# A change to a kernel

A Trainium2 kernel in Tile. Each change is traced through the code before it is run; then its result is given, and at the end why.

## The inputs

From the reference program:

~~~python
D_MODEL = 1024
BATCH = 1
SEQ = 1024
DEPTH = 1
GRID_W = 64
D_MIX = 2 * D_MODEL
SSM_HEADS = 16
SSM_HEAD_DIM = 64
D_SSM = SSM_HEADS * SSM_HEAD_DIM
SSM_GROUPS = 2
HEADS_PER_GROUP = SSM_HEADS // SSM_GROUPS
D_STATE = 128
D_CONV = 5
CHUNK = 128
CONV_DIM = D_SSM + 2 * SSM_GROUPS * D_STATE
NA_HEADS = 16
NA_HEAD_DIM = 64
D_NA = NA_HEADS * NA_HEAD_DIM
NA_MAX_ROWS = 8
NA_COLS = 16
D_FF = 4 * D_MODEL
PROJ_DIM = D_SSM + CONV_DIM + 2 * SSM_HEADS + 3 * D_NA
EPS = 1e-5
kernel_name = "hymba_ssd_natten_sqrelu_block"
_drawn_inputs = setup_inputs
def setup_inputs(seed: int = 0) -> dict:
    key = jax.random.key(seed)
    ks = jax.random.split(key, 20)
    f32 = jnp.float32
    L = DEPTH
    nrm = lambda k, shape, s: jax.random.normal(k, shape, f32) * s
    dt0 = jnp.exp(jax.random.uniform(ks[4], (L, 2, SSM_HEADS), f32, np.log(1e-3), np.log(1e-1)))
    dt_bias = dt0 + jnp.log(-jnp.expm1(-dt0))
    a_log = jnp.log(jax.random.uniform(ks[5], (L, 2, SSM_HEADS), f32, 1.0, 16.0))
    return {
        "x": jax.random.normal(ks[0], (BATCH, SEQ, D_MODEL), f32),
        "norm_mix_w": 1.0 + nrm(ks[1], (L, D_MODEL), 0.02),
        "w_in": nrm(ks[2], (L, D_MODEL, PROJ_DIM), D_MODEL ** -0.5),
        "conv_w": nrm(ks[3], (L, D_CONV, CONV_DIM), D_CONV ** -0.5),
        "conv_b": nrm(ks[6], (L, CONV_DIM), 0.02),
        "dt_bias_fwd": dt_bias[:, 0],
        "dt_bias_bwd": dt_bias[:, 1],
        "a_log_fwd": a_log[:, 0],
        "a_log_bwd": a_log[:, 1],
        "d_skip": 1.0 + nrm(ks[7], (L, SSM_HEADS), 0.02),
        "ssm_norm_w": 1.0 + nrm(ks[8], (L, D_SSM), 0.02),
        "q_norm_w": 1.0 + nrm(ks[9], (L, NA_HEAD_DIM), 0.02),
        "k_norm_w": 1.0 + nrm(ks[10], (L, NA_HEAD_DIM), 0.02),
        "rel_pos_bias": nrm(ks[11], (L, NA_HEADS, 2 * NA_MAX_ROWS - 1, 2 * NA_COLS - 1), 0.1),
        "w_out": nrm(ks[12], (L, D_MIX, D_MODEL), D_MIX ** -0.5),
        "norm_mlp_w": 1.0 + nrm(ks[13], (L, D_MODEL), 0.02),
        "w_mlp_in": nrm(ks[14], (L, D_MODEL, D_FF), D_MODEL ** -0.5),
        "w_mlp_out": nrm(ks[15], (L, D_FF, D_MODEL), D_FF ** -0.5),
    }
def setup_inputs(seed=0):
    import zlib
    import numpy as np
    out = dict(_drawn_inputs(seed))
    spreads = {}
    factors = {'norm_mix_w': 2.885,
     'conv_b': 2.881,
     'd_skip': 8.0,
     'ssm_norm_w': 5.012,
     'q_norm_w': 8.0,
     'k_norm_w': 8.0,
     'rel_pos_bias': 6.867,
     'norm_mlp_w': 3.349}
    for name, (base, spread) in spreads.items():
        noise = np.random.default_rng([zlib.crc32(name.encode()), seed]).standard_normal(out[name].shape)
        drawn = base * np.exp(spread * noise) if base else spread * noise
        out[name] = __import__('jax').numpy.asarray(drawn.astype(out[name].dtype))
    for name, factor in factors.items():
        out[name] = (out[name] * factor).astype(out[name].dtype)
    return out
~~~

## The kernel

This version passes the check below. Parts that the changes do not touch are left out, as marked.

~~~python
from contextlib import ExitStack
from functools import partial
import numpy as np
import concourse.bass as bass
import concourse.tile as tile
from concourse import mybir
from concourse._compat import with_exitstack
F32 = mybir.dt.float32
F32R = mybir.dt.float32r
BF16 = mybir.dt.bfloat16
I32 = mybir.dt.int32
AF = mybir.ActivationFunctionType
# ... lines 13 to 15 left out
P = 128
T = 1024
D = 1024
NT = T // P
KD = D // P
PROJ = 5664
OFF_Z, OFF_X, OFF_DT, OFF_Q, OFF_K, OFF_V = 0, 1024, 2560, 2592, 3616, 4640
# ... lines 23 to 25 left out
HD = 64
def shape_constants():
    i = np.arange(P)
    ident = np.eye(P, dtype=np.float32)
# ... lines 30 to 33 left out
    lmask = (i[None, :] < i[:, None]).astype(np.int32)
    qi, qj = i // 8, i % 8
    r0 = np.clip(qi - 4, 0, 8)
# ... lines 37 to 46 left out
    return cst, lmask, np.concatenate(parts, axis=1)
# ... lines 48 to 73 left out
):
    nc = tc.nc
    mul, add, sub = ALU.mult, ALU.add, ALU.subtract
    cp = ctx.enter_context(tc.tile_pool(name="cp", bufs=1))
    wp = ctx.enter_context(tc.tile_pool(name="wp", bufs=1))
    ps = ctx.enter_context(tc.tile_pool(name="ps", bufs=1, space=PSUM))
    dr = ctx.enter_context(tc.tile_pool(name="dr", bufs=1, space=DRAM))
    phase = {}
    def enter_phase(ph, i, mm, extra):
        phase["ps"] = ph.enter_context(
            tc.tile_pool(name=f"ps{i}", bufs=1, space=PSUM, reuse_waits="tile")
# ... lines 85 to 94 left out
    def ps_mm(name="mm"):
        return phase["ps"].tile([P, 512], F32, tag="mm", name=name, bufs=phase["mm"])
    def ps_tp(name="tp"):
        return ps.tile([P, 512], F32, tag="tp", name=name, bufs=2)
    def ps_s(name="s"):
        return ps.tile([P, 512], F32, tag="s", name=name, bufs=2)
    def ps_v(name="v"):
        return phase["ps"].tile([P, 512], F32, tag="v", name=name, bufs=phase["v"])
    q_dr = dr.tile([8, 4, HD, T], F32, name="q_dr")
    k_dr = dr.tile([2, 2, 4, P, T], F32, name="k_dr")
    v_dr = dr.tile([NT, P, 16, 2, HD], F32, name="v_dr")
    sz_dr = dr.tile([NT, P, D], F32, name="sz_dr")
    xs_dr = dr.tile([NT, P, D], F32, name="xs_dr")
    seg_dr = dr.tile([2, NT, P, 2, 512], F32, name="seg_dr")
    sb_dr = dr.tile([2, NT, P, 512], F32, name="sb_dr")
# ... lines 110 to 112 left out
    cum_dr = dr.tile([2, P, P], F32, name="cum_dr")
    t2_dr = dr.tile([16, 16, 8, 384], F32, name="t2_dr")
    t1_dr = dr.tile([16, 8, 31, 24], F32, name="t1_dr")
    ident = cp.tile([P, P], F32, name="ident")
    half = cp.tile([P, 8], F32, name="half")
    nc.gpsimd.memset(half, -0.5)
    def load_w(view, lo_eng, n=1024):
# ... lines 120 to 123 left out
        raw = rpool.tile(
# ... lines 125 to 137 left out
    def load_w_nat(src, r0, nk, c0, lo_eng):
        tiles = []
        for k2 in range(nk // 2):
            v = src[r0 + 256 * k2 : r0 + 256 * (k2 + 1), c0 : c0 + 512]
            tiles.append(load_w(v.rearrange("(a p) f -> p a f", p=P), lo_eng))
        def get(k):
            hi, lo = tiles[k // 2]
            s = slice((k % 2) * 512, (k % 2) * 512 + 512)
            return hi[:, s], lo[:, s]
        return get
    def load_w_col(src, c0, n, lo_eng):
        v = src[:, c0 : c0 + n]
        hi, lo = load_w(v.rearrange("(k p) f -> p k f", p=P), lo_eng, KD * n)
        def get(k):
            s = slice(k * n, (k + 1) * n)
            return hi[:, s], lo[:, s]
        return get
    def mm3(pt, ah, al, bh, bl, first, last):
        nc.tensor.matmul(pt, lhsT=ah, rhs=bh, start=first, stop=False)
        nc.tensor.matmul(pt, lhsT=ah, rhs=bl, start=False, stop=False)
        return nc.tensor.matmul(pt, lhsT=al, rhs=bh, start=False, stop=last)
    def split_to(hl, src, eng):
        nc.scalar.activation(hl[0], src, AF.Copy)
        eng.tensor_tensor(hl[1], src, hl[0].bitcast(F32), op=sub)
    def split_from_psum(hi, lo, src, scalar=None):
        if scalar is None:
            top = nc.scalar.activation(hi, src, AF.Copy)
            nc.vector.tensor_tensor(lo, src, hi.bitcast(F32), op=sub)
        else:
            top = nc.scalar.activation(hi, src, AF.Copy, scale=scalar)
            nc.vector.scalar_tensor_tensor(
                lo, src, scalar, hi.bitcast(F32), op0=mul, op1=sub
            )
        return top
# ... lines 172 to 176 left out
    def inv_rms(pool, ss, n, width, tag):
        r = pool.tile([P, width], F32, tag=tag, name=tag, bufs=2)
        nc.gpsimd.tensor_scalar(r, ss, 1.0 / n, EPS, op0=mul, op1=add)
        nc.gpsimd.tensor_tensor(r, r, half[:, 0:width], op=ALU.pow)
        return r
    with ExitStack() as ph:
        enter_phase(ph, 1, 3, 1)
        hp = ph.enter_context(tc.tile_pool(name="hp", bufs=1))
        hTh = hp.tile([P, KD, T], F32R, name="hTh")
        hTl = hp.tile([P, KD, T], F32R, name="hTl")
        sp = ph.enter_context(tc.tile_pool(name="sp", bufs=1, side="right"))
        bT = sp.tile([P, 2, T], F32, name="bT")
        cT = sp.tile([P, 2, T], F32, name="cT")
        bNh = sp.tile([P, NT, 2, P], F32R, name="bNh")
        bNl = sp.tile([P, NT, 2, P], F32R, name="bNl")
        acum = sp.tile([P, 2, NT, 16], F32, name="acum")
        c1 = sp.tile([P, 2, NT, 16], F32, name="c1")
        e1 = sp.tile([P, 2, NT, 16], F32, name="e1")
        ed = sp.tile([P, 2, NT, 16], F32, name="ed")
        wd = sp.tile([P, 2, NT, 16], F32, name="wd")
        dt = sp.tile([P, 2, NT, 16], F32, name="dt")
        rcol = cp.tile([P, NT], F32, name="rcol")
        p1 = ExitStack()
        rp = p1.enter_context(tc.tile_pool(name="rp", bufs=1, side="right", reuse_waits="tile"))
        rrow = rp.tile([P, T], F32, name="rrow")
        with ExitStack() as p0:
            xp = p0.enter_context(tc.tile_pool(name="xp", bufs=8, side="right", reuse_waits="tile"))
            ssq = rp.tile([P, NT], F32, name="ssq")
            nrow = xp.tile([KD, P], F32, name="nrow", bufs=1)
            ncol = rp.tile([P, KD], F32, name="ncol")
            xb = x[0].rearrange("(i b j) d -> i b j d", b=8, j=8)
            xts = [xp.tile([P, D], F32, tag="xt", name="xt") for _ in range(NT)]
            early = {}
            def early_w(*fts):
                for ft in fts:
                    early[ft] = load_w_col(w_in[0], OFF_X + ft * P, P, nc.gpsimd)
            nc.sync.dma_start(ident, cst_d[:, 0:P])
            nc.sync.dma_start(nrow, norm_mix_w[0].rearrange("(k p) -> k p", p=P))
            for h in range(2):
                ts = range(4 * h, 4 * h + 4)
                for g in range(2):
                    s = slice(g * 512, (g + 1) * 512)
# ... lines 219 to 222 left out
                if h == 0:
# ... lines 224 to 226 left out
                    pn = ps_tp("pn")
                    nc.tensor.transpose(pn[:, 0:KD], nrow, ident[0:KD, 0:KD])
                    nc.vector.tensor_copy(ncol, pn[:, 0:KD])
                    early_w(9, 10, 11)
                for k in range(KD):
                    pt = (ps_tp, ps_s)[k % 2]("ptn")
                    for j, t in enumerate(ts):
                        nc.tensor.transpose(
                            pt[:, j * P : (j + 1) * P], xts[t][:, k * P : (k + 1) * P], ident
                        )
                    d = (slice(None), k, slice(h * 512, (h + 1) * 512))
                    top = split_from_psum(hTh[d], hTl[d], pt, ncol[:, k : k + 1])
                with tc.issue_after(top.ins):
                    for t in ts:
                        nc.scalar.activation(
                            xts[t], xts[t], AF.Square, accum_out=ssq[:, t : t + 1]
                        )
                s = slice(4 * h, 4 * h + 4)
                nc.gpsimd.tensor_scalar(rcol[:, s], ssq[:, s], 1.0 / D, EPS, op0=mul, op1=add)
                nc.gpsimd.tensor_tensor(rcol[:, s], rcol[:, s], half[:, s], op=ALU.pow)
                dg = rp.tile([P, 4, P], F32, tag="zs", name="dg", bufs=2)
                nc.vector.tensor_tensor(
                    dg,
                    ident.unsqueeze(1).broadcast_to([P, 4, P]),
                    rcol[:, s].unsqueeze(2).broadcast_to([P, 4, P]),
                    op=mul,
# ... lines 253 to 257 left out
        nc.sync.dma_start(prow[0:60, :], conv_w[0].rearrange("k (t p) -> (k t) p", p=P))
        nc.sync.dma_start(prow[60:72, :], conv_b[0].rearrange("(t p) -> t p", p=P))
        nc.sync.dma_start(prow[72:80, :], ssm_norm_w[0].rearrange("(t p) -> t p", p=P))
        for j in range(2):
            nc.sync.dma_start(prow[80:81, j * HD : (j + 1) * HD], q_norm_w)
            nc.sync.dma_start(prow[81:82, j * HD : (j + 1) * HD], k_norm_w)
        pp = ps_tp("pp")
        nc.tensor.transpose(pp[:, 0:82], prow, ident[0:82, 0:82])
        pcol = cp.tile([P, 82], F32, name="pcol")
        nc.vector.tensor_copy(pcol, pp[:, 0:82])
        nc.vector.tensor_scalar(
            pcol[:, 80:81], pcol[:, 80:81], HD**-0.5, None, op0=mul
        )
        lmask = sp.tile([P, P], I32, name="lmask")
        nc.sync.dma_start(lmask, lmask_d)
        dsk = sp.tile([P, 16], F32, name="dsk")
        nc.sync.dma_start(dsk, d_skip.partition_broadcast(P)[:, 0, :])
        def hb(v):
# ... lines 276 to 315 stand in the diff
                    wraw, w_in[0, :, OFF_DT : OFF_DT + 32].rearrange("(k p) f -> p k f", p=P)
                )
                wdt = qp.tile([P, KD, 2, 32], F32R, tag="xn", name="wdt")
                nc.scalar.activation(wdt[:, :, 0], wraw, AF.Copy)
                nc.gpsimd.tensor_tensor(
                    wdt[:, :, 1], wraw, wdt[:, :, 0].bitcast(F32), op=sub
                )
                dtT = qp.tile([P, T], F32, tag="acc", name="dtT")
                for h in range(2):
                    pt = ps_mm("pdt")
                    s = slice(h * 512, (h + 1) * 512)
                    for k in range(KD):
                        for i, ht in enumerate((hTh, hTl)):
                            nc.tensor.matmul(
                                pt[0:64],
                                lhsT=wdt[:, k].rearrange("p a f -> p (a f)"),
                                rhs=ht[:, k, s],
                                start=k + i == 0,
                                stop=k + i == KD,
# ... lines 335 to 337 left out
                    nc.vector.tensor_tensor(g, g, from_blocks(pt[32:64, :]), op=add)
                    nc.vector.tensor_tensor(g, g, from_blocks(rrow[0:32, s]), op=mul)
                ptd = ps_tp("ptd")
                for t in range(NT):
                    nc.tensor.transpose(
                        ptd[:, t * 32 : (t + 1) * 32],
                        dtT[0:32, t * P : (t + 1) * P],
                        ident[0:32, 0:32],
                    )
                bias = qp.tile([P, 2, 16], F32, name="bias", bufs=1)
                nega = qp.tile([P, 2, 16], F32, name="nega", bufs=1)
                nc.sync.dma_start(bias[:, 0, :], dt_bias_fwd.partition_broadcast(P)[:, 0, :])
                nc.sync.dma_start(bias[:, 1, :], dt_bias_bwd.partition_broadcast(P)[:, 0, :])
                nc.sync.dma_start(nega[:, 0, :], a_log_fwd.partition_broadcast(P)[:, 0, :])
                nc.sync.dma_start(nega[:, 1, :], a_log_bwd.partition_broadcast(P)[:, 0, :])
                sm = [P, 2, NT, 16]
                def tmp(name):
                    return qp.tile(sm, F32, tag="sm" + name, name=name, bufs=1)
                def bc(a):
                    return a.unsqueeze(2).broadcast_to(sm)
                xr = tmp("xr")
                nc.vector.tensor_tensor(
# ... lines 360 to 362 left out
                    op=add,
                )
                na = tmp("na")
                nc.vector.scalar_tensor_tensor(na, xr, -1.0, xr, op0=mul, op1=ALU.min)
# ... lines 367 to 369 left out
                nc.vector.tensor_scalar(nega, nega, -1.0, None, op0=mul)
                tt = tmp("tt")
                nc.vector.tensor_scalar(tt, u, 2.0, None, op0=add)
                nc.vector.reciprocal(tt, tt)
                nc.vector.tensor_tensor(tt, tt, u, op=mul)
                t2 = tmp("t2")
                nc.vector.tensor_tensor(t2, tt, tt, op=mul)
                pl = tmp("pl")
                nc.vector.tensor_scalar(pl, t2, 1.0 / 17, None, op0=mul)
                for n in (15, 13, 11, 9, 7, 5, 3):
                    nc.vector.scalar_tensor_tensor(pl, pl, 1.0 / n, t2, op0=add, op1=mul)
                nc.vector.scalar_tensor_tensor(pl, pl, 1.0, tt, op0=add, op1=mul)
                nc.vector.tensor_scalar(xr, xr, 0.0, None, op0=ALU.max)
                nc.vector.scalar_tensor_tensor(dt, pl, 2.0, xr, op0=mul, op1=add)
                la = tmp("la")
                nc.vector.tensor_tensor(la, dt, bc(nega), op=mul)
# ... lines 386 to 391 left out
                nc.scalar.activation(ed, pcv[:, 1], AF.Exp)
                nc.vector.tensor_tensor(wd, pcv[:, 1], acum, op=sub)
                nc.scalar.activation(wd, wd, AF.Exp)
                nc.vector.tensor_tensor(wd, wd, dt, op=mul)
                nc.scalar.activation(e1, acum, AF.Exp)
                nc.vector.tensor_scalar(c1, dt, 1e-37, None, op0=ALU.max)
                nc.scalar.activation(c1, c1, AF.Ln)
                nc.vector.tensor_tensor(c1, acum, c1, op=sub)
                ptc = ps_tp("ptc")
                for d in range(2):
                    nc.tensor.transpose(ptc[:, d * P : (d + 1) * P], acum[:, d], ident)
                cum = qp.tile([P, 256], F32, name="cum", bufs=1)
                nc.vector.tensor_copy(cum, ptc[:, 0:256])
                for d in range(2):
                    nc.sync.dma_start(cum_dr[d], cum[:, d * P : (d + 1) * P])
            def xbc(fts):
                todo = []
                for ft in fts:
                    eng = nc.gpsimd if ft > 7 else nc.vector
                    get = early.get(ft) or load_w_col(w_in[0], OFF_X + ft * P, P, eng)
                    ub = qp.tile([P, T + 4], F32, tag="ub", name="ub", bufs=4)
                    nc.gpsimd.memset(ub[:, 0:2], 0.0)
                    nc.gpsimd.memset(ub[:, T + 2 : T + 4], 0.0)
                    todo.append((ft, get, ub))
                for h in range(2):
                    for ft, get, ub in todo:
                        pt = ps_mm("px")
                        proj_col(get, P, h, pt)
                        nc.vector.tensor_tensor(
# ... lines 421 to 423 left out
                            op=mul,
                        )
                for ft, get, ub in todo:
                    conv(ft, ub)
            def conv(ft, ub):
                def tap(k):
                    return pcol[:, k * 12 + ft : k * 12 + ft + 1]
                acc = qp.tile([P, T], F32, tag="acc", name="acc")
                nc.scalar.activation(
# ... lines 433 to 435 left out
                    bias=pcol[:, 60 + ft : 61 + ft],
                    scale=tap(0),
                )
                for k in range(1, 5):
                    nc.vector.scalar_tensor_tensor(
                        acc, ub[:, k : k + T], tap(k), acc, op0=mul, op1=add
                    )
                dst = acc if ft < 8 else (bT, cT)[(ft - 8) // 2][:, ft % 2, :]
                nc.scalar.activation(dst, acc, AF.Silu)
                if ft >= 10:
                    return
                xn = qp.tile([P, NT, P], F32, tag="xn", name="xn") if ft < 8 else None
                for g in range(2):
                    pt = ps_tp("ptx")
                    for j in range(4):
                        c = 4 * g + j
                        nc.tensor.transpose(
                            pt[:, j * P : (j + 1) * P],
                            dst[:, c * P : (c + 1) * P],
                            ident,
                        )
                    pv = pt.rearrange("p (j f) -> p j f", j=4)
                    if ft < 8:
                        nc.scalar.copy(xn[:, 4 * g : 4 * g + 4, :], pv)
                    else:
                        s = (slice(None), slice(4 * g, 4 * g + 4), ft - 8)
                        split_from_psum(bNh[s], bNl[s], pv)
                if ft < 8:
                    nc.sync.dma_start(
                        xs_dr[:, :, ft * P : (ft + 1) * P].rearrange("c p f -> p c f"),
                        xn,
                    )
            xbc((8, 9, 10, 11))
# ... lines 469 to 506 stand in the diff
                    pt = ps_mm("pz")
                    for k in range(KD):
# ... lines 509 to 523 stand in the diff
            nc.gpsimd.memset(zt, 0.0)
            for r0 in (0, 23):
                nc.sync.dma_start(
                    t1_dr[:, :, r0 : r0 + 8, :].rearrange("h j r c -> (h j) (r c)"), zt
                )
            for j in range(8):
                nc.sync.dma_start(t1_dr[:, j, 8:23, :], rel_pos_bias[0, :, :, 7 - j : 31 - j])
            for i in range(16):
                nc.sync.dma_start(
                    t2_dr[:, i],
                    t1_dr[:, :, 15 - i : 31 - i, :].rearrange("h j r c -> h j (r c)"),
                )
            def gated(y1, c, g):
                gs = slice(g * 512, (g + 1) * 512)
                sz = qp.tile([P, 512], F32, tag="sz", name="sz")
                nc.sync.dma_start(sz, sz_dr[c, :, gs])
                nc.vector.tensor_tensor(y1, y1, sz, op=mul)
                ss = qp.tile([P, 1], F32, tag="ss", name="ss")
                nc.scalar.activation(sz, y1, AF.Square, accum_out=ss)
                r = inv_rms(qp, ss, 512, 1, "ry")
# ... lines 544 to 584 stand in the diff
                nc.vector.scalar_tensor_tensor(
                    jk, cb, 1.0, ident, op0=mul, op1=mul, accum_out=cd
                )
                cf = qp.tile([P, 8], F32, tag="cf", name="cf")
                nc.vector.scalar_tensor_tensor(
                    cf, dt[:, 1, c, hs], cd, dsk[:, hs], op0=mul, op1=add
                )
                y1 = qp.tile([P, 512], F32, tag="y1", name="y1")
                nc.gpsimd.tensor_tensor(h8(y1), h8(xs), hb(cf), op=mul)
                for gm in gms:
# ... lines 595 to 605 stand in the diff
                with tc.issue_after(mark):
                    mm3(pS, bNh[:, c, g, :], bNl[:, c, g, :], *xhl, True, True)
                if c == 0:
                    st[g] = qp.tile([P, 512], F32, tag="st", name="st", bufs=1)
                    nc.vector.tensor_copy(st[g], pS)
                else:
# ... lines 612 to 617 stand in the diff
            def finish(c, g, xs, gms, y1, mark):
                pd = ps_v("pd")
                with tc.issue_after(mark):
                    for e in range(8):
                        nc.tensor.matmul(
                            pd[:, e * HD : (e + 1) * HD],
                            lhsT=gms[e // 4][:, e % 4, :],
                            rhs=xs[:, e * HD : (e + 1) * HD],
                            start=True,
                            stop=True,
# ... lines 628 to 709 stand in the diff
        for a, b, f, l in ((ah, bh, first, False), (ah, bl, False, False), (al, bh, False, last)):
            nc.tensor.matmul(pt, lhsT=a, rhs=b, start=f, stop=l, skip_group_check=True)
    ring = {"raw": 0, "hl": 0}
    def ring_tile(key, pools, tags, dts):
        n = ring[key]
        ring[key] += 1
        pool = pools[n % len(pools)]
        return [
            pool.tile([P, 1024], d, tag=t, name=t, bufs=pools.count(pool))
            for t, d in zip(tags, dts)
        ]
    x2_dr = dr.tile([NT, P, D], F32, name="x2_dr")
    act_dr = [dr.tile([7, P, 4, 512], F32, name=f"act_dr{i}") for i in range(4)]
    x2s = ExitStack()
    x2p = x2s.enter_context(tc.tile_pool(name="x2p", bufs=1, reuse_waits="tile"))
    x2 = x2p.tile([P, NT, D], F32, name="x2")
    b0s = ExitStack()
    with ExitStack() as ph:
        enter_phase(ph, 2, 2, 0)
        b0 = b0s.enter_context(
            tc.tile_pool(name="b0", bufs=2, side="right", reuse_waits="tile")
        )
        pa = ExitStack()
        yp, cb, yt, b1, ap = (
            pa.enter_context(
                tc.tile_pool(name=n, bufs=2, side="right", reuse_waits="tile")
# ... lines 736 to 740 left out
        def split_na(yh, yl, y, eng):
            nc.scalar.activation(yh, y, AF.Copy)
            eng.tensor_tensor(yl, y, yh.bitcast(F32), op=sub)
        def w_out_part(part, yt):
            for f in range(4 * part + len(yt), 4 * part + 4):
# ... lines 746 to 748 left out
                if f < 8:
# ... lines 750 to 754 left out
                    for h in range(2):
                        pt = ps_tp("pty")
                        for j in range(4):
                            c = 4 * h + j
                            nc.tensor.transpose(
                                pt[:, j * P : (j + 1) * P], yf[:, c * P : (c + 1) * P], ident
                            )
                        pts.append(pt)
                    for h in range(2):
                        s = slice(h * 512, (h + 1) * 512)
                        split_from_psum(
                            yh[:, s], yl[:, s], pts[h], pcol[:, 72 + f : 73 + f]
# ... lines 767 to 770 left out
                yt.append((yh, yl))
            for h, t in ((h, t) for h in range(2) for t in range(NT)):
                if t == 0:
                    get = load_w_nat(w_out[0], 512 * part, 4, 512 * h, nc.gpsimd)
                pt = ps_mm("po")
                s = slice(t * P, (t + 1) * P)
                for k in range(4):
                    yh, yl = yt[k]
                    mm3(pt, yh[:, s], yl[:, s], *get(k), k == 0, k == 3)
# ... lines 780 to 784 left out
                nc.vector.tensor_tensor(d, d, pt, op=add)
                yield
        filler = []
        done = [0]
        def fill(n=1):
            while filler and n:
                try:
                    next(filler[0])
                    n -= 1
                except StopIteration:
                    filler.pop(0)
        kls = {}
        def load_qkv(p):
            bp = (b0, b1)[p % 2]
            q = bp.tile([P, 2, T], F32R, tag="q", name="q", bufs=1)
            nc.sync.dma_start(q.bitcast(F32), q_dr[p].rearrange("(h a) d t -> (a d) h t", h=2))
            k = bp.tile([P, 2, T], F32R, tag="k", name="k", bufs=1)
            for j in range(2):
                nc.sync.dma_start(
                    k[j * HD : (j + 1) * HD].bitcast(F32), k_dr[p // 4, 0, p % 4].rearrange("(h d) t -> d h t", h=2)
                )
            if p < 2:
                kls[p] = bp.tile([P, 2, T], F32R, tag="kl", name="kl", bufs=1)
                for j in range(2):
                    nc.gpsimd.memset(kls[p][HD * (1 - j) : HD * (2 - j), j].bitcast(F32), 0.0)
            kl = kls[p % 2]
            for j in range(2):
                hp = slice(HD * j, HD * j + HD)
                nc.sync.dma_start(kl[hp, j].bitcast(F32), k_dr[p // 4, 1, p % 4, hp])
# ... lines 814 to 819 left out
        def bias_for(h):
            raw = cb.tile([P, 384], F32, tag="braw", name="braw", bufs=1)
# ... lines 822 to 835 left out
        def attend(hh, mb, q, k, kl, v, yT, den, late):
            hp = slice(HD * hh, HD * hh + HD)
            nmx = ap.tile([P, 8], F32, tag="nmx", name="nmx")
            pv = [ps_v("pv0"), None]
            def weigh(g):
                b0, b1 = max(g - 1, 0), min(g + 2, NT)
                for i in range(2):
                    c0, c1 = max(b0, 4 * i), min(b1, 4 * i + 4)
                    if c0 >= c1:
                        continue
                    first, last = g == 3 * i, g == 4 + 3 * i
# ... lines 847 to 857 left out
                    if last:
                        yo = to_grid(yT[hp], i)
# ... lines 860 to 864 left out
            for b in range(NT):
# ... lines 866 to 874 left out
                mark = nc.tensor.matmul(
# ... lines 876 to 879 left out
                nc.vector.tensor_tensor_reduce(
# ... lines 881 to 883 left out
                    scale=-1.0,
# ... lines 885 to 889 left out
                nc.scalar.activation(
# ... lines 891 to 894 left out
                    scale=-1.0,
# ... lines 896 to 919 left out
        def divide(p, yT, den):
# ... lines 921 to 927 left out
            rb = ap.tile([P, T], F32, tag="rb", name="rb", bufs=1)
# ... lines 929 to 933 left out
            for h in range(2):
                yo = to_grid(yT, h)
# ... lines 936 to 946 left out
                    hl = b0.tile([P, 2, T], F32R, tag=tag, name="hl", bufs=1)
# ... lines 948 to 952 left out
        last = []
# ... lines 954 to 969 left out
        wq, hA = (
            b0s.enter_context(tc.tile_pool(name=n, bufs=1, side="right", reuse_waits="tile"))
# ... lines 972 to 984 left out
        np_ = ph.enter_context(tc.tile_pool(name="np", bufs=2, reuse_waits="tile"))
# ... lines 986 to 988 left out
        for k2 in range(2):
            raw = wp.tile([P, 1024], F32, tag="wraw", name="wraw", bufs=2)
            r0 = 1536 + 256 * k2
# ... lines 992 to 1020 left out
        before = None
        for t in range(NT):
# ... lines 1023 to 1033 left out
            ss = np_.tile([P, 1], F32, tag="ss", name="ss")
# ... lines 1035 to 1042 left out
        return ring_tile("raw", raws, ("wraw",), (F32,))[0]
    def w_split(src, eng):
        hl = ring_tile("hl", hls, ("wh", "wl"), (F32R, F32R))
        split_to(hl, src, eng)
        return hl
    with ExitStack() as ph:
        phase["ps"] = ph.enter_context(
            tc.tile_pool(name="ps3", bufs=1, space=PSUM, reuse_waits="tile")
# ... lines 1051 to 1185 left out
    with ExitStack() as ph:
        phase["ps"] = ph.enter_context(
            tc.tile_pool(name="ps4", bufs=1, space=PSUM, reuse_waits="tile")
        )
        rb, wy, x0, ra, a2, a1, ar_ = (
            ph.enter_context(tc.tile_pool(name=n, bufs=1, side="right", reuse_waits="tile"))
            for n in ("rb", "wy", "x0", "ra", "a2", "a1", "ar")
        )
        x1, a3 = (
            ph.enter_context(tc.tile_pool(name=n, bufs=1, reuse_waits="tile")) for n in ("x1", "a3")
# ... lines 1196 to 1205 left out
                return ring_tile("raw", raw_a, ("wraw",), (F32,))[0]
            return ring_tile("rb", raw_b, ("wraw",), (F32,))[0]
# ... lines 1208 to 1219 left out
        for fb in range(4):
# ... lines 1221 to 1225 left out
            with ExitStack() as order:
                if fb == 1:
                    order.enter_context(tc.issue_after(begun.ins))
                for n in ("11", "21", "12", "22"):
                    for u in range(2):
                        r0 = (2 * fb + u) * 512 + (int(n[0]) - 1) * 256
# ... lines 1232 to 1241 left out
            X = [ps_mm("px2") for _ in range(4)]
# ... lines 1243 to 1304 left out
def kernel(**inputs):
# ... lines 1306 to 1313 left out
    for name, a in given + list(shaped):
        arrays[name] = a
        args.append(
            nc.dram_tensor(name, a.shape, mybir.dt.from_np(a.dtype), kind="ExternalInput").ap()
        )
    args.append(nc.dram_tensor("out_0_dram", (1, T, D), F32, kind="ExternalOutput").ap())
# ... lines 1320 to 1323 left out
~~~

## The check

Each version is built for the chip and then run in the instruction-level simulator with its race detector on. The run must end, and the outputs must be finite and agree with the reference within bounds. A version can fail by a data race, a semaphore race, a deadlock, NaN or inf, wrong values, a read of memory that it has not written, or a refusal by the build. The simulator fills memory that was never written with NaN and refuses most reads of bytes that still belong to an earlier tile. Tile gives a tile its slot at its first write; tiles of one tag take their slots in the order in which the code first writes them, while other ready work may be reordered; a deadlock over slots is found when the kernel is built.

## Change 1, to the kernel above

~~~diff
--- before.py
+++ after.py
@@ -276,40 +276,100 @@
             return v.unsqueeze(2).broadcast_to([P, 8, HD])
         def h8(v):
             return v.rearrange("p (e d) -> p e d", d=HD)
+        def qkv_proj(off, g):
+            get = load_w_nat(w_in[0], 0, KD, off + 512 * g, nc.vector)
+            for b in range(NT):
+                pt = ps_mm("pq")
+                for k in range(KD):
+                    s = (slice(None), k, slice(b * P, (b + 1) * P))
+                    mark = mm3(pt, hTh[s], hTl[s], *get(k), k == 0, k == KD - 1)
+                yield b, pt, rcol[:, b : b + 1], mark.ins
+        def normed(pt, rt):
+            qn = hp.tile([P, 512], F32, tag="qn", name="qn", bufs=2)
+            act = nc.scalar.activation(qn, pt, AF.Square, scale=rt)
+            ss = hp.tile([P, 8], F32, tag="sq", name="sq", bufs=2)
+            nc.vector.tensor_reduce(ss, h8(qn), axis=mybir.AxisListType.X, op=add)
+            r = inv_rms(hp, ss, HD, 8, "rq")
+            nc.vector.scalar_tensor_tensor(h8(qn), h8(pt), rt, hb(r), op0=mul, op1=mul)
+            return qn, act.ins
+        def turned_split(qn, w, mark):
+            tp = ps_tp("ptq")
+            with tc.issue_after(mark):
+                for j in range(4):
+                    s = slice(j * P, (j + 1) * P)
+                    nc.tensor.transpose(tp[:, s], qn[:, s], ident)
+            hl = hp.tile([P, 2, 512], F32R, tag="hl", name="hl", bufs=2)
+            split_from_psum(hl[:, 0], hl[:, 1], tp, w)
+            return hl.bitcast(F32).rearrange("f a (p t) -> f a p t", p=4)
+        def store_q(g, b, qn, mark):
+            hl = turned_split(qn, pcol[:, 80:81], mark)
+            s = slice(b * P, (b + 1) * P)
+            for j in range(2):
+                for a in range(2):
+                    nc.scalar.dma_start(
+                        q_dr[4 * g : 4 * g + 4, 2 * j + (a ^ j), :, s].rearrange("p d t -> d p t"),
+                        hl[j * HD : (j + 1) * HD, a],
+                    )
+        def store_k(g, b, qn, mark):
+            hl = turned_split(qn, pcol[:, 81:82], mark)
+            nc.scalar.dma_start(
+                k_dr[g, :, :, :, b * P : (b + 1) * P].rearrange("a p f t -> f (a p) t"),
+                hl.rearrange("f a p t -> f (a p) t"),
+            )
+        def qkv_units():
+            held = None
+            for g in range(2):
+                for off in (OFF_Q, OFF_K, OFF_V):
+                    for b, pt, rt, mark in qkv_proj(off, g):
+                        if held is not None:
+                            held(mark)
+                            held = None
+                        if off == OFF_V:
+                            hl = hp.tile([P, 8, 2, HD], F32R, tag="hl", name="hl", bufs=2)
+                            split_from_psum(hl[:, :, 0], hl[:, :, 1], h8(pt), rt)
+                            nc.scalar.dma_start(v_dr[b, :, 8 * g : 8 * g + 8], hl.bitcast(F32))
+                            act = None
+                        else:
+                            qn, act = normed(pt, rt)
+                            held = partial(store_q if off == OFF_Q else store_k, g, b, qn)
+                        yield mark, act
         def proj_col(get, m, h, pt):
             for k in range(KD):
                 wh, wl = get(k)
                 s = (slice(None), k, slice(h * 512, (h + 1) * 512))
                 mm3(pt[0:m, :], wh, wl, hTh[s], hTl[s], k == 0, k == KD - 1)
+        def seg_load(pool, bufs, g, c, q):
+            rb = pool.tile([P, 2, 4, P], F32, tag="rb", name="rb", bufs=bufs)
+            r0 = c * 16 + 8 * g + 4 * q
+            nc.sync.dma_start(
+                rb.rearrange("p d h s -> p d (h s)"),
+                cum_dr[:, r0 : r0 + 4, :].rearrange("d h s -> d (h s)").partition_broadcast(P),
+            )
+            return rb
+        def seg_make(rb, g, c, q):
+            h0 = 8 * g + 4 * q
+            for d in range(2):
+                nc.gpsimd.tensor_tensor(
+                    rb[:, d],
+                    rb[:, d],
+                    c1[:, d, c, h0 : h0 + 4].unsqueeze(2).broadcast_to([P, 4, P]),
+                    op=sub,
+                )
+            nc.vector.copy_predicated(
+                rb[:, 0], lmask.unsqueeze(1).broadcast_to([P, 4, P]), rb[:, 1]
+            )
+        def seg_store(rb, g, c, q):
+            nc.scalar.dma_start(seg_dr[g, c, :, q], rb[:, 0].rearrange("p h s -> p (h s)"))
+        def weighed(pool, bufs, d, c, g, xs):
+            xw = pool.tile([P, 512], F32, tag="xw", name="xw", bufs=bufs)
+            hs = slice(8 * g, 8 * g + 8)
+            nc.gpsimd.tensor_tensor(h8(xw), h8(xs), hb(wd[:, d, c, hs]), op=mul)
+            hl = [pool.tile([P, 512], F32R, tag=f"x{i}", name="xhl", bufs=bufs) for i in "hl"]
+            split_to(hl, xw, nc.vector)
+            return hl
         with p1:
             pq = ExitStack()
             qp = pq.enter_context(tc.tile_pool(name="qp", bufs=2, side="right", reuse_waits="tile"))
-            def segment(pool, bufs, g, c, q):
-                h0 = 8 * g + 4 * q
-                rb = pool.tile([P, 2, 4, P], F32, tag="rb", name="rb", bufs=bufs)
-                r0 = c * 16 + h0
-                nc.sync.dma_start(
-                    rb.rearrange("p d h s -> p d (h s)"),
-                    cum_dr[:, r0 : r0 + 4, :]
-                    .rearrange("d h s -> d (h s)")
-                    .partition_broadcast(P),
-                )
-                for d in range(2):
-                    nc.gpsimd.tensor_tensor(
-                        rb[:, d],
-                        rb[:, d],
-                        c1[:, d, c, h0 : h0 + 4].unsqueeze(2).broadcast_to([P, 4, P]),
-                        op=sub,
-                    )
-                nc.vector.copy_predicated(
-                    rb[:, 0],
-                    lmask.unsqueeze(1).broadcast_to([P, 4, P]),
-                    rb[:, 1],
-                )
-                nc.sync.dma_start(
-                    seg_dr[g, c, :, q], rb[:, 0].rearrange("p h s -> p (h s)")
-                )
-            segs = [(g, c, q) for g in range(2) for c in range(NT) for q in range(2)]
             def decays():
                 wraw = qp.tile([P, KD, 32], F32, tag="smxr", name="wraw", bufs=1)
                 nc.sync.dma_start(
@@ -469,38 +529,52 @@
             decays()
             for ft in range(8):
                 xbc((ft,))
-                segment(rp, 2, *segs.pop(0))
             pq.close()
             zp = p1.enter_context(tc.tile_pool(name="zp", bufs=2, side="right", reuse_waits="tile"))
-            sb = {}
-            def weighed(pool, bufs, d, c, g, xs):
-                xw = pool.tile([P, 512], F32, tag="xw", name="xw", bufs=bufs)
-                hs = slice(8 * g, 8 * g + 8)
-                nc.gpsimd.tensor_tensor(h8(xw), h8(xs), hb(wd[:, d, c, hs]), op=mul)
-                hl = [pool.tile([P, 512], F32R, tag=f"x{i}", name="xhl", bufs=bufs) for i in "hl"]
-                split_to(hl, xw, nc.vector)
-                return hl
-            def state_in(c, g):
-                xs = zp.tile([P, 512], F32, tag="xs", name="xs")
-                nc.sync.dma_start(xs, xs_dr[c, :, g * 512 : (g + 1) * 512])
-                return c, g, weighed(zp, 2, 1, c, g, xs)
-            def state_out(c, g, hl):
-                pS = ps_s("pS")
-                mm3(pS, bNh[:, c, g, :], bNl[:, c, g, :], *hl, True, True)
-                new = zp.tile([P, 512], F32, tag="st", name="st")
-                if g not in sb:
-                    nc.vector.tensor_copy(new, pS)
-                else:
-                    nc.gpsimd.tensor_tensor(
-                        h8(new), h8(sb[g]), hb(ed[:, 1, c, 8 * g : 8 * g + 8]), op=mul
-                    )
-                    nc.vector.tensor_tensor(new, new, pS, op=add)
-                sb[g] = new
-                nc.sync.dma_start(sb_dr[g, c - 1], new)
+            back = [(NT - 1 - n % 7, n // 7) for n in range(14)]
+            segs = [(g, c, q) for g in range(2) for c in range(NT) for q in range(2)]
+            xs_, hl_, st_, rb_, made = {}, {}, [], {}, []
+            last = {}
+            def beside(n, mark, act):
+                with tc.issue_after(act):
+                    while st_:
+                        c, g, new = st_.pop(0)
+                        nc.scalar.dma_start(sb_dr[g, c - 1], new)
+                    while made:
+                        seg_store(*made.pop(0))
+                if n - 4 in hl_:
+                    c, g = back[n - 4]
+                    hl = hl_.pop(n - 4)
+                    pS = ps_s("pS")
+                    with tc.issue_after(mark):
+                        mm3(pS, bNh[:, c, g, :], bNl[:, c, g, :], *hl, True, True)
+                    new = zp.tile([P, 512], F32, tag="st", name="st", bufs=3)
+                    if g in last:
+                        dec = ed[:, 1, c, 8 * g : 8 * g + 8]
+                        nc.gpsimd.tensor_tensor(h8(new), h8(last[g]), hb(dec), op=mul)
+                        nc.vector.tensor_tensor(new, new, pS, op=add)
+                    else:
+                        nc.vector.tensor_copy(new, pS)
+                    last[g] = new
+                    st_.append((c, g, new))
+                if n - 2 in xs_:
+                    c, g = back[n - 2]
+                    hl_[n - 2] = weighed(zp, 3, 1, c, g, xs_.pop(n - 2))
+                for m in rb_.pop(n - 2, ()):
+                    made.append(m)
+                    seg_make(*m)
+                if n < 14:
+                    c, g = back[n]
+                    xs_[n] = zp.tile([P, 512], F32, tag="xs", name="xs", bufs=3)
+                    nc.sync.dma_start(xs_[n], xs_dr[c, :, g * 512 : (g + 1) * 512])
+                if 0 < n < 18:
+                    rb_[n] = []
+                    for _ in range(2 if n in (5, 9, 13) else 1):
+                        sg = segs.pop(0)
+                        rb_[n].append((seg_load(zp, 4, *sg), *sg))
             szb = sz_dr.rearrange("c p f -> (c p) f").rearrange(
                 "(i b j) f -> i b j f", b=8, j=8
             )
-            ready = []
             for g in range(2):
                 get = load_w_nat(w_in[0], 0, KD, OFF_Z + 512 * g, nc.vector)
                 for t in range(NT):
@@ -509,15 +583,12 @@
                         s = (slice(None), k, slice(t * P, (t + 1) * P))
                         mark = mm3(pt, hTh[s], hTl[s], *get(k), k == 0, k == KD - 1)
                     zs = rp.tile([P, 512], F32, tag="zs", name="zs", bufs=2)
-                    nc.scalar.activation(zs, pt, AF.Silu, scale=rcol[:, t : t + 1])
+                    act = nc.scalar.activation(zs, pt, AF.Silu, scale=rcol[:, t : t + 1])
                     nc.scalar.dma_start(szb[:, t, :, g * 512 : (g + 1) * 512], zs)
-                    n = 8 * g + t
-                    if n > 1:
-                        with tc.issue_after(mark.ins):
-                            state_out(*ready.pop(0))
-                    if n < 14:
-                        ready.append(state_in(NT - 1 - n % 7, n // 7))
-                    segment(rp, 2, *segs.pop(0))
+                    beside(8 * g + t, mark.ins, act.ins)
+            units = qkv_units()
+            for n in range(16, 21):
+                beside(n, *next(units))
         with ExitStack() as p2:
             qp = p2.enter_context(tc.tile_pool(name="qs", bufs=2, side="right", reuse_waits="tile"))
             zt = qp.tile([P, 192], F32, tag="y1", name="zt")
@@ -544,41 +615,30 @@
                 nc.scalar.activation(y1, y1, AF.Copy, scale=r)
                 nc.scalar.dma_start(y_dr[c, :, gs], y1)
             def prepare(c, g):
-                gs = slice(g * 512, (g + 1) * 512)
                 xs = qp.tile([P, 512], F32, tag="xs", name="xs")
-                nc.sync.dma_start(xs, xs_dr[c, :, gs])
+                nc.sync.dma_start(xs, xs_dr[c, :, g * 512 : (g + 1) * 512])
                 gms = []
                 for q in range(2):
                     gm = qp.tile([P, 4, P], F32, tag=f"gm{q}", name="gm")
                     nc.sync.dma_start(gm.rearrange("p h s -> p (h s)"), seg_dr[g, c, :, q])
                     nc.scalar.activation(gm, gm, AF.Exp)
                     gms.append(gm)
-                ct = cT[:, g, c * P : (c + 1) * P]
                 chl = [qp.tile([P, P], F32R, tag=f"c{i}", name="chl") for i in "hl"]
-                split_to(chl, ct, nc.vector)
-                back = None
-                if c < NT - 1:
-                    raw = qp.tile([P, 512], F32, tag="sb", name="sb", bufs=1)
-                    nc.sync.dma_start(raw, sb_dr[g, c])
-                    back = [
-                        qp.tile([P, 512], F32R, tag=f"b{i}", name="shl", bufs=1) for i in "hl"
-                    ]
-                    split_to(back, raw, nc.vector)
-                    xhl = weighed(qp, 1, 0, c, g, xs)
-                else:
-                    xhl = None
-                return xs, gms, chl, back, xhl
-            def inside(c, g, xs, gms, chl, sts):
+                split_to(chl, cT[:, g, c * P : (c + 1) * P], nc.vector)
+                if c == NT - 1:
+                    return xs, gms, chl, None, None
+                raw = qp.tile([P, 512], F32, tag="sb", name="sb", bufs=1)
+                nc.sync.dma_start(raw, sb_dr[g, c])
+                shl = [qp.tile([P, 512], F32R, tag=f"b{i}", name="shl", bufs=1) for i in "hl"]
+                split_to(shl, raw, nc.vector)
+                return xs, gms, chl, shl, weighed(qp, 1, 0, c, g, xs)
+            def inside(c, g, xs, gms):
                 hs = slice(8 * g, 8 * g + 8)
                 cs = slice(c * P, (c + 1) * P)
                 pcb = ps_tp("pcb")
                 nc.tensor.matmul(
                     pcb[:, 0:P], lhsT=bT[:, g, cs], rhs=cT[:, g, cs], start=True, stop=True
                 )
-                pys = {}
-                for d in sts:
-                    pys[d] = ps_s("py")
-                    mm3(pys[d], *chl, *sts[d], True, True)
                 cb = pcb[:, 0:P]
                 jk = pcb[:, P : 2 * P]
                 cd = qp.tile([P, 1], F32, tag="cd", name="cd")
@@ -595,11 +655,15 @@
                     nc.vector.tensor_tensor(
                         gm, gm, cb.unsqueeze(1).broadcast_to([P, 4, P]), op=mul
                     )
-                for d in sts:
-                    yo = qp.tile([P, 512], F32, tag="yo", name="yo")
-                    nc.vector.tensor_tensor(h8(yo), h8(pys[d]), hb(e1[:, d, c, hs]), op=mul)
-                    nc.gpsimd.tensor_tensor(y1, y1, yo, op=add)
                 return y1
+            def carried(d, c, g, chl, hl, y1, mark):
+                py = ps_s("py")
+                with tc.issue_after(mark):
+                    mm3(py, *chl, *hl, True, True)
+                yo = qp.tile([P, 512], F32, tag="yo", name="yo")
+                e = e1[:, d, c, 8 * g : 8 * g + 8]
+                nc.vector.tensor_tensor(h8(yo), h8(py), hb(e), op=mul)
+                nc.gpsimd.tensor_tensor(y1, y1, yo, op=add)
             st = {}
             def carry(c, g, xhl, mark):
                 pS = ps_s("pS")
@@ -612,6 +676,7 @@
                     dec = ed[:, 0, c, 8 * g : 8 * g + 8]
                     nc.gpsimd.tensor_tensor(h8(st[g]), h8(st[g]), hb(dec), op=mul)
                     nc.vector.tensor_tensor(st[g], st[g], pS, op=add)
+            def split_state(g):
                 hl = [qp.tile([P, 512], F32R, tag=f"s{i}", name="shl", bufs=1) for i in "hl"]
                 split_to(hl, st[g], nc.vector)
                 return hl
@@ -628,82 +693,36 @@
                         )
                 nc.vector.tensor_tensor(y1, y1, pd, op=add)
                 gated(y1, c, g)
-            def qkv_proj(off, g):
-                get = load_w_nat(w_in[0], 0, KD, off + 512 * g, nc.vector)
-                for b in range(NT):
-                    pt = ps_mm("pq")
-                    for k in range(KD):
-                        s = (slice(None), k, slice(b * P, (b + 1) * P))
-                        mark = mm3(pt, hTh[s], hTl[s], *get(k), k == 0, k == KD - 1)
-                    yield b, pt, rcol[:, b : b + 1], mark.ins
-            def normed_split(pt, rt, w):
-                qn = hp.tile([P, 512], F32, tag="qn", name="qn", bufs=2)
-                nc.scalar.activation(qn, pt, AF.Square, scale=rt)
-                ss = hp.tile([P, 8], F32, tag="sq", name="sq", bufs=2)
-                nc.vector.tensor_reduce(ss, h8(qn), axis=mybir.AxisListType.X, op=add)
-                r = inv_rms(hp, ss, HD, 8, "rq")
-                nc.vector.scalar_tensor_tensor(
-                    h8(qn), h8(pt), rt, hb(r), op0=mul, op1=mul
-                )
-                tp = ps_tp("ptq")
-                for j in range(4):
-                    s = slice(j * P, (j + 1) * P)
-                    nc.tensor.transpose(tp[:, s], qn[:, s], ident)
-                hl = hp.tile([P, 2, 512], F32R, tag="hl", name="hl", bufs=2)
-                split_from_psum(hl[:, 0], hl[:, 1], tp, w)
-                return hl.bitcast(F32).rearrange("f a (p t) -> f a p t", p=4)
-            def qkv_units():
-                for g in range(2):
-                    ps4 = slice(4 * g, 4 * g + 4)
-                    for b, pt, rt, mark in qkv_proj(OFF_Q, g):
-                        hl = normed_split(pt, rt, pcol[:, 80:81])
-                        s = slice(b * P, (b + 1) * P)
-                        for j in range(2):
-                            for a in range(2):
-                                nc.scalar.dma_start(
-                                    q_dr[ps4, 2 * j + (a ^ j), :, s].rearrange("p d t -> d p t"),
-                                    hl[j * HD : (j + 1) * HD, a],
-                                )
-                        yield mark
-                    for b, pt, rt, mark in qkv_proj(OFF_K, g):
-                        hl = normed_split(pt, rt, pcol[:, 81:82])
-                        nc.scalar.dma_start(
-                            k_dr[g, :, :, :, b * P : (b + 1) * P].rearrange(
-                                "a p f t -> f (a p) t"
-                            ),
-                            hl.rearrange("f a p t -> f (a p) t"),
-                        )
-                        yield mark
-                    for b, pt, rt, mark in qkv_proj(OFF_V, g):
-                        hl = hp.tile([P, 8, 2, HD], F32R, tag="hl", name="hl", bufs=2)
-                        split_from_psum(hl[:, :, 0], hl[:, :, 1], h8(pt), rt)
-                        nc.scalar.dma_start(v_dr[b, :, 8 * g : 8 * g + 8], hl.bitcast(F32))
-                        yield mark
-            units = qkv_units()
             steps = [(c, g) for g in range(2) for c in range(NT)]
             held = prepare(*steps[0])
-            mark = next(units)
+            mark, _ = next(units)
             ahead = {}
+            made = []
             for n, (c, g) in enumerate(steps):
-                xs, gms, chl, back, xhl = held
-                sts = {}
-                if back:
-                    sts[1] = back
+                xs, gms, chl, shl, xhl = held
+                if xhl:
+                    carry(c, g, xhl, mark)
+                y1 = inside(c, g, xs, gms)
+                if shl:
+                    carried(1, c, g, chl, shl, y1, mark)
+                while made:
+                    seg_store(*made.pop(0))
+                mark, _ = next(units)
                 if c > 0:
-                    sts[0] = ahead[g]
-                y1 = inside(c, g, xs, gms, chl, sts)
+                    carried(0, c, g, chl, ahead[g], y1, mark)
+                if xhl:
+                    ahead[g] = split_state(g)
                 if n + 1 < len(steps):
                     held = prepare(*steps[n + 1])
-                mark = next(units)
-                if xhl:
-                    ahead[g] = carry(c, g, xhl, mark)
+                if segs:
+                    sg = segs.pop(0)
+                    made.append((seg_load(qp, 1, *sg), *sg))
+                    seg_make(*made[-1])
+                mark, _ = next(units)
                 finish(c, g, xs, gms, y1, mark)
-                mark = next(units)
-                if segs:
-                    segment(qp, 1, *segs.pop(0))
-                if n % 2:
-                    mark = next(units)
-            for mark in units:
+                if n % 2 and n < 14:
+                    mark, _ = next(units)
+            for _ in units:
                 pass
     ORD = (1, 2, 6, 5, 7, 3, 4)
     def chain(pt, ah, al, bh, bl, first, last):
~~~

### Trace

1. Hunks, in order.
 - Hunk 1 moves `qkv_proj` up and splits `normed_split` into `normed` and `turned_split` (pool `hp`, tags `qn`, `sq`, `rq`, `hl`; PSUM tag `tp`). It adds `store_q`, `store_k` and a delayed `held`, and the units now yield `(mark, act)`. `segment` becomes `seg_load`, `seg_make` and `seg_store`, and `weighed` moves up.
 - Hunk 2 drops the segments beside `xbc`. It adds `beside` with `zp` tags `xs`, `xw`, `xh`, `xl`, `st` at 3 buffers and `rb` at 4.
 - Hunk 3 calls `beside` for n = 0..15 in the Z loop and for n = 16..20 with the first qkv units.
 - Hunk 4 trims `prepare` and takes the inter-chunk matmuls out of `inside`.
 - Hunk 5 adds `carried` (tag `s`, tag `yo`). Hunk 6 splits `split_state` from `carry`.
 - Hunk 7 rewrites the step loop.

2. Are there exactly enough units? There are 2 x 3 x 8 = 48. `range(16, 21)` takes 5, the one before the loop takes 1, and two per step take 32, which makes 38. The extra at n = 1, 3, ..., 13 takes 7, making 45. `for _ in units` drains 3. No `next` meets the end of the generator.

3. Is `act` ever None inside `tc.issue_after(act)`? Units 0..4 are `OFF_Q`, b = 0..4, so `qn, act = normed(pt, rt)` gives an ACT instruction. V units yield None only to callers that discard it, with `mark, _` or `for _ in units`. The guarded stores are `nc.scalar.dma_start`, on the same engine as `act`.

4. Delayed `held`. Unit 0 makes `qn0` and holds `store_q` on it. Unit 1 runs its matmuls, then `held(mark)` transposes `qn0` after unit 1's mark, then `normed` writes `qn1`. With `bufs=2`, `qn2` waits for the transposes of `qn0`, which are earlier in the code. At K b=7, `held` runs at V b=0 before `hl` is drawn for V. The final unit is V and leaves nothing held. `partial` binds g, b and qn at creation and is imported. Both stores use the former dimensions and `pcol` columns: nothing is lost.

5. Backward state, `back[n] = (7 - n % 7, n // 7)`.
 - n = 0 loads `xs_[0]` for (7,0). n = 2 pops it into `hl_[0]`. n = 4 multiplies and copies to `new`. n = 5 stores `sb_dr[0, 6]`.
 - Middle: m = 6 is (1,0), multiplied at n = 10 and stored at n = 11 into `sb_dr[0, 0]`. m = 7 is (7,1), multiplied at n = 11, where `g in last` is false, so it copies.
 - Last: m = 13 is (1,1), split at 15, multiplied at 17, stored at 18.
 - Each later trip computes `last[g]` times `ed[:, 1, c]` plus `pS`, the former recurrence. `prepare` reads `sb_dr[g, c]` only for c < 7, and all seven entries per g are written.

6. Slots in `zp`. `xs_` holds n-2, n-1 and n, and n-2 is consumed before n is loaded: three suffice. For `hl_`, m = n-4 is consumed before m = n-2 is made. For `st`, the previous store precedes the new tile, and the previous tile is read by the decay. `rb` is made two trips after its load and stored three trips after, with the store at the head of `beside`. At n = 5 the live tiles are 3, 4, 5, 5; at n = 6 they are 4, 5, 5, 6; at n = 7, 5, 5, 6, 7; at n = 9, 7, 8, 9, 9. Four is the maximum and four are given. No slot waits on later code.

7. Are all segments made and stored? Trips 1..17 give 17 plus 3 extras, so indices 0..19. `rb_[17]` is made at n = 19 and stored at n = 20, so `made` is empty when it is rebound and `p1` closes with no pending reader. Steps 0..11 load indices 20..31, and each is stored in the following step by `while made`, the last at step 12.

8. Does any `prepare` read `seg_dr` before its store? `prepare(steps[0])` needs 0 and 1. At step n, `prepare` needs up to 2n + 3, while stores emitted by then reach min(31, 19 + n). At n = 8 that is 19 against 27; at n = 12, 27 against 31; at n = 14, 31 against 31. The store is emitted first, and Tile's history of the DRAM tile orders a read behind it, so moving the store to the ACT queue does not remove the wait.

9. Step loop state. At c = 0, `carry` allocates `st[g]`, no `carried(0)` runs, and `split_state` makes `ahead[g]`. At c = 3, `carry` changes `st[g]` first, but `carried(0)` reads the tiles in `ahead[g]`, split at c = 2; only afterwards does `split_state` rewrite tags `sh`, `sl` (bufs=1). At c = 7, `xhl` and `shl` are None and `ahead[g]` from c = 6 is used. Chunk c therefore sees the state before c.

10. Single-buffer tags in `qs`. `sb` and `xw` are last read by `split_to` inside `prepare`, `bh`, `bl` by `carried(1)`, and `xh`, `xl` by `carry`; all precede the `prepare` that redraws them. `rb` at 1 is stored before the next `seg_load`. `xs`, `gm0` and `gm1` of step n are read by `finish` after `prepare(n+1)`, and two slots cover that.

11. PSUM. Tag `s` carries `pS`, `py`, `py`, and each is evacuated by a vector instruction emitted before a third is wanted. Tag `tp` carries `pcb` and `ptq`; `pcb` is finished inside `inside`. Each is a 2 KiB tile, so two live tiles do not share a bank, and `mm3(..., True, True)` begins with `start=True`, clearing only its own bank's bits. GpSimd receives `y1`, `yo`, `xw`, `rb` and `st`, all in SBUF; `py` and `pS` go through VectorE. That satisfies the rule in the Trainium skill's "PSUM — Partial Sum Buffer" that GpSimd has no PSUM access.

12. Can the `issue_after` edges close a cycle? Every `mark` or `act` is emitted before the block that names it, and steps 4, 6, 10 and 11 show each slot released by earlier code. Code order is itself a feasible schedule, so no wait is circular.

13. Space. New `zp` is 5 x 3 x 2048 + 4 x 4096 = 47104 bytes. The former peak with `qp` had 4 x 4112 + 2 x 4096 + 2 x 4096 = 32832, plus at least six printed 1 KiB `sm` tags, `cum` 1024 and `bias`/`nega` 256, giving 40256, plus 8192 for `rb` in `rp`: 48448. The new peak there is below the old. `hp` gains no tag; only first use moves earlier. `cp` receives `rcol` and `pcol` after `wp` and `hp` were opened, so pool sizes cover later tiles and early use of `hp` needs no new room. `qs` keeps its tags.

14. Weights. The first unit calls `load_w_nat` after the last Z matmul, so no other weight set is live. The slot lines of `load_w` are left out; the order of its callers (Z, then qkv) is unchanged.

15. Names. `last`, `made` and `held` are rebound later, but `beside` is not called after `made` or `last` changes. `inside` still defines `hs` and `cs`.

16. Weighing: no fault was found. The riskiest new access is `prepare`'s read of `seg_dr`, with production delayed over three trips and two loops; `seg_store(*made.pop(0))` ahead of `prepare`, with the counts of step 8, closes it. Next comes `ahead[g]`, closed by `carried(0, ...)` preceding `split_state(g)`. The version is expected to pass, with left-out lines as the remaining doubt.

Verdict before the run: it passes the check (chance of passing: 90 in 100).

### Result

The version passed the check. It also gave the right result on a Trainium2 chip.

## Why change 1 passed

A near version produced NaN or inf:

~~~text
NonfiniteError: seg_dr_71 has 65536 nan elements, 100%
~~~

From that version to this one:

~~~diff
--- before.py
+++ after.py
@@ -561,7 +561,7 @@
                     c, g = back[n - 2]
                     hl_[n - 2] = weighed(zp, 3, 1, c, g, xs_.pop(n - 2))
-                if n - 2 in rb_:
-                    made.append(rb_.pop(n - 2))
-                    seg_make(*made[-1])
+                for m in rb_.pop(n - 2, ()):
+                    made.append(m)
+                    seg_make(*m)
                 if n < 14:
                     c, g = back[n]
@@ -569,6 +569,8 @@
                     nc.sync.dma_start(xs_[n], xs_dr[c, :, g * 512 : (g + 1) * 512])
                 if 0 < n < 18:
-                    sg = segs.pop(0)
-                    rb_[n] = seg_load(zp, 4, *sg), *sg
+                    rb_[n] = []
+                    for _ in range(2 if n in (5, 9, 13) else 1):
+                        sg = segs.pop(0)
+                        rb_[n].append((seg_load(zp, 4, *sg), *sg))
             szb = sz_dr.rearrange("c p f -> (c p) f").rearrange(
                 "(i b j) f -> i b j f", b=8, j=8
~~~

The tightest place is a `seg_dr` block that must be stored before `prepare` reads it. `prepare(*steps[n + 1])` reads blocks 2n+2 and 2n+3, and `seg_store` runs one step after `seg_load`.

In the passing version, `for _ in range(2 if n in (5, 9, 13) else 1)` over trips 1..17 takes 20 blocks, 0..19. Step n then loads block 20+n, and the stores emitted before its `prepare` reach min(31, 19+n). At n = 14 block 31 is needed, and it was stored in step 12.

The near version took one block per trip, 17 in all. Step n loaded block 17+n, and its stores before `prepare` reached 16+n. That suffices up to n = 13 (29 against 29). At n = 14 `prepare` needs 30 and 31, but 30 is the last one stored. Block 31, `(1, 7, 1)`, is loaded only after that `prepare`, so the read has no earlier write to wait for.

The message fits exactly: one block is 128 x 512 = 65536 elements, all NaN. The message names the tensor but not the block, so block 31 is likely, derived from the count. The deciding rule comes from the code: the write must be emitted before the read. The NaN fill is the check's.

The trace in hindsight. Step 8 decided it: it compared the blocks `prepare` needs with the stores emitted by then, and correctly ended at "at n = 14, 31 against 31". Step 7 supplied the count of 20 blocks (17 plus 3) that the near version lacked.

Recounted, the unit total (5 + 1 + 32 + 7 + 3 = 48), the four `rb` slots and the 47104 bytes of `zp` all hold. 

The `load_w` slots of step 14 rested on left-out lines. The pass settles that doubt, the slot-cycle doubt of step 12 and the space doubt of step 13 for the build, and the chip run also gave the right result.

To carry over. When production of DRAM blocks is spread over earlier loops and delayed by a pipeline stage, compare at each consumer trip the highest block read with the highest block whose store is already emitted, through the last trips, where a consumer taking two per step catches a producer making one.
